# A change to a kernel

A Trainium2 kernel in raw Bass for eight cores. Each change is traced through the code before it is run; then its result is given, and at the end why.

## The inputs

From the reference program:

~~~python
D_MODEL = 1024
BATCH = 2
SEQ = 16384
DEPTH = 2
DEC_BATCH = 8
DEC_SEQ = 16
PAST_LEN = 1024
CHUNK = 64
WINDOW = 128
N_WIN_CHUNKS = WINDOW // CHUNK
HEAD_DIM = 64
N_Q_HEADS = 8
N_KV_HEADS = 2
GROUP = N_Q_HEADS // N_KV_HEADS
ATTN_WIDTH = N_Q_HEADS * HEAD_DIM
KV_WIDTH = N_KV_HEADS * HEAD_DIM
POOL_WINDOWS = (2, 4, 8, 16)
N_POOL_GROUPS = 4
POOL_WIDTH = 512
POOL_GROUP_DIM = POOL_WIDTH // N_POOL_GROUPS
POOL_MAXW = max(POOL_WINDOWS)
POOL_HIST = POOL_MAXW - 1
N_BRANCHES = 2
IN_WIDTH = ATTN_WIDTH + 2 * KV_WIDTH + POOL_WIDTH + N_BRANCHES * D_MODEL
D_FF = 2816
CONV_WIDTH = 3
CONV_HIST = CONV_WIDTH - 1
EPS = 1e-6
NEG_INF = -1e30
kernel_name = "hybrid_streaming_swa_pool_convffn_step"
def setup_inputs(seed: int = 0) -> dict:
    key = jax.random.key(seed)
    ks = jax.random.split(key, 24)
    def nrm(k, shape, scale):
        return jax.random.normal(k, shape, jnp.float32) * scale
    return {
        'x_prompt': nrm(ks[0], (BATCH, SEQ, D_MODEL), 1.0),
        'x_sample': nrm(ks[1], (DEC_BATCH, DEC_SEQ, D_MODEL), 1.0),
        'cache_k': nrm(ks[2], (DEPTH, DEC_BATCH, WINDOW, N_KV_HEADS, HEAD_DIM), 1.0),
        'cache_v': nrm(ks[3], (DEPTH, DEC_BATCH, WINDOW, N_KV_HEADS, HEAD_DIM), 1.0),
        'state_pool': nrm(ks[4], (DEPTH, DEC_BATCH, POOL_HIST, POOL_WIDTH), 1.0),
        'state_conv': nrm(ks[5], (DEPTH, DEC_BATCH, CONV_HIST, 2 * D_FF), 1.0),
        'norm_mix': 1.0 + nrm(ks[6], (DEPTH, D_MODEL), 0.05),
        'w_in': nrm(ks[7], (DEPTH, D_MODEL, IN_WIDTH), D_MODEL ** -0.5),
        'q_norm': 1.0 + nrm(ks[8], (DEPTH, HEAD_DIM), 0.05),
        'k_norm': 1.0 + nrm(ks[9], (DEPTH, HEAD_DIM), 0.05),
        'sinks': nrm(ks[10], (DEPTH, N_Q_HEADS), 1.0),
        'w_pool': nrm(ks[11], (DEPTH, N_POOL_GROUPS, POOL_GROUP_DIM, POOL_GROUP_DIM), POOL_GROUP_DIM ** -0.5),
        'pool_scale': 1.0 + nrm(ks[12], (DEPTH, POOL_WIDTH), 0.05),
        'w_br_attn': nrm(ks[13], (DEPTH, ATTN_WIDTH, D_MODEL), ATTN_WIDTH ** -0.5),
        'w_br_pool': nrm(ks[14], (DEPTH, POOL_WIDTH, D_MODEL), POOL_WIDTH ** -0.5),
        'gate_bias': nrm(ks[15], (DEPTH, N_BRANCHES, D_MODEL), 0.01),
        'w_out': nrm(ks[16], (DEPTH, D_MODEL, D_MODEL), D_MODEL ** -0.5),
        'norm_ffn': 1.0 + nrm(ks[17], (DEPTH, D_MODEL), 0.05),
        'w_up': nrm(ks[18], (DEPTH, D_MODEL, 2 * D_FF), D_MODEL ** -0.5),
        'conv_w': nrm(ks[19], (DEPTH, CONV_WIDTH, 2 * D_FF), CONV_WIDTH ** -0.5),
        'conv_b': nrm(ks[20], (DEPTH, 2 * D_FF), 0.01),
        'w_down': nrm(ks[21], (DEPTH, D_FF, D_MODEL), D_FF ** -0.5),
    }
~~~

## The kernel

This version passes the check below. Parts that the changes do not touch are left out, as marked.

~~~python
from contextlib import ExitStack
import numpy as np
import concourse.bass as bass
import concourse.mybir as mybir
from concourse.bass_utils import run_bass_kernel_spmd
F32 = mybir.dt.float32
BF16 = mybir.dt.bfloat16
ACTF = mybir.ActivationFunctionType
ALU = mybir.AluOpType
NCORES = 8
D = 1024
KT = 8
OWN = 4096
HALO = 384
TS = 16
TP = HALO + OWN
TT = TP + TS
EPS = 1e-6
DFF = 2816
NCH = 44
NJ = 22
PVL = 222
NXS = 4
NWS = 12
NFG = 9
FW = 480
# ... lines 27 to 33 stand in the diff
        self.out = None
        self.ins = ()
        self.kw = {}
    def _take(self, what, kw, *names):
        self.what, self.out, self.ins, self.kw = what, kw["out"], [kw[n] for n in names if n in kw], kw
    def matmul(self, **kw):
        self._take("matmul", kw, "lhsT", "rhs")
    def transpose(self, **kw):
        self._take("transpose", kw, "in_")
    def activation(self, **kw):
# ... lines 44 to 50 left out
    def tensor_copy(self, **kw):
        self._take("tensor_copy", kw, "in_")
# ... lines 53 to 56 left out
    def memset(self, out, value):
        self._take("memset", {"out": out})
def _free(ap):
    return int(np.prod(ap.shape[1:]))
TABLE_OF = {ACTF.Gelu: "gelu", ACTF.Tanh: "tanh", ACTF.Ln: "log", ACTF.Exp: "log"}
TO_PE, TO_OTHER, DRAIN, TABLE = 144, 100, 160, 1280
SWITCH, RUN_PV = 100, 580.0
DMA_START, DMA_END, DMA_RATE = 1400, 600, 280.0
def _estimate(op):
    p = _Probe()
    op.fn(p)
    n = _free(p.out)
# ... lines 69 to 75 stand in the diff
    if op.eng == "pe":
        if p.what == "transpose":
            return 56.0
        n = _free(p.ins[1])
        if p.ins[1].dtype == F32:
            return n * 4 / 2.4
        c = max(n / 2.4 + 2.5, 25.0)
        return c * 0.76 if p.ins[0].shape[0] == 64 and n >= 256 else c
    if op.eng == "act":
        op.table = TABLE_OF.get(p.kw["func"])
        return n * 0.835 + (260 if psum and "bias" in p.kw else 165)
    if op.eng == "dve":
        op.shared = len(p.ins) == 2 and not psum
        if p.what == "tensor_copy" and p.ins[0].dtype == BF16:
            return n * 0.5 + 160
        return n / 0.96 + 165
    op.shared = True
    return n * (2.2 if p.what == "tensor_tensor" else 1.0) + 100
class Sched:
    ENGS = ["pe", "act", "dve", "pool", "sp"]
    def __init__(self, nc, es, nsem=4):
        self.nc = nc
        self.es = es
        self.ops = []
# ... lines 100 to 102 left out
        for e in self.ENGS:
# ... lines 104 to 109 left out
    def region(self, res, lo, hi, phase):
        for other, (l2, h2, p2) in self.ranges.items():
            if p2 != phase and lo < h2 and l2 < hi:
                self.over.setdefault(res, []).append(other)
                self.over.setdefault(other, []).append(res)
        self.ranges[res] = (lo, hi, phase)
    def op(self, eng, fn, reads=(), writes=()):
        o = _Op()
        o.alias = tuple(dict.fromkeys(x for r in writes for x in self.over.get(r, ())))
        o.eng = eng; o.fn = fn; o.reads = tuple(reads); o.writes = tuple(writes)
        o.kind = "op"; o.stream = None; o.is_output = False
        o.waits = []; o.signal = False; o.sig = None; o.K = None; o.epoch = self.epoch
        o.gidx = len(self.ops)
        o.chain = None
        o.span = None
        o.half = False
        self.ops.append(o)
        return o
    def dma(self, eng, fn, reads=(), writes=(), stream=None, is_output=False, chain=None):
        o = self.op(eng, fn, reads, writes)
        o.chain = chain
        o.kind = "dma"
        o.stream = stream
        o.is_output = is_output
        if stream not in self.stream_sem:
            self.stream_sem[stream] = self.es.enter_context(self.nc.semaphore(f"dsem_{stream}"))
            self.stream_cnt[stream] = 0
        o.sidx = self.stream_cnt[stream]
        self.stream_cnt[stream] += 1
        if is_output:
            self.out_streams.add(stream)
        return o
    def _edges(self):
# ... lines 143 to 145 left out
        for op in self.ops:
            deps = {}
            for r in op.reads:
# ... lines 149 to 151 left out
                if r.startswith("ps"):
                    for rd in readers.get(r, ()):
                        if rd.eng != op.eng:
                            deps[rd] = True
            for wr in op.writes + op.alias:
                w = last_writer.get(wr)
                if w is not None:
                    deps[w] = True
                for rd in readers.get(wr, ()):
                    if rd is not op:
                        deps[rd] = True
            if op.kind == "dma":
                prev = stream_last.get(op.stream)
# ... lines 165 to 167 left out
                c = op.chain
                while c is not None:
                    deps.pop(c, None)
                    c = c.chain
            for r in op.reads:
                readers.setdefault(r, []).append(op)
            for wr in op.writes:
                last_writer[wr] = op
                readers[wr] = []
            op.preds = list(deps)
    def arrange(self):
        self._edges()
        since = {e: [] for e in self.ENGS}
        for op in self.ops:
            op.cost = _estimate(op)
            op.succ = []
            op.after = [] if op.chain is None else [op.chain]
            if op.kind == "dma" or op.eng == "sp":
                op.after += since[op.eng]
                since[op.eng] = [op]
            else:
# ... lines 189 to 200 stand in the diff
                if p.kind != "dma" and p.eng == "pe" and op.eng == "pe":
                    t = max(t, p.start + p.cost)
                else:
                    t = max(t, p.end + (TO_PE if op.eng == "pe" else TO_OTHER))
# ... lines 205 to 225 stand in the diff
            pend[e].remove(pick)
            op = pick[2]
            if op.table is not None and op.table != table:
                t += TABLE
                table = op.table
            if e == "pe" and op.half != halves:
                t += SWITCH
                halves = op.half
            op.start = t
            if op.shared:
# ... lines 236 to 249 stand in the diff
        readers = {}
        stream_last = {}
        eng_ops = {e: [] for e in self.ENGS}
        eng_K = {e: {} for e in self.ENGS}
        for op in self.ops:
            deps = {}
            for r in op.reads:
                w = last_writer.get(r)
                if w is not None:
                    deps[w] = "raw"
                if r.startswith("ps"):
                    for rd in readers.get(r, ()):
                        if rd.eng != op.eng and rd not in deps:
                            deps[rd] = "rar"
            for wr in op.writes:
                w = last_writer.get(wr)
                if w is not None and w not in deps:
                    deps[w] = "waw"
                for rd in readers.get(wr, ()):
                    if rd is not op and rd not in deps:
                        deps[rd] = "war"
            for al in op.alias:
                w = last_writer.get(al)
                if w is not None and w not in deps:
                    deps[w] = "waw"
                for rd in readers.get(al, ()):
                    if rd is not op and rd not in deps:
                        deps[rd] = "war"
            if op.kind == "dma":
                prev = stream_last.get(op.stream)
# ... lines 280 to 282 left out
                c = op.chain
                while c is not None:
                    deps.pop(c, None)
                    c = c.chain
            for r in op.reads:
# ... lines 288 to 321 left out
        for e in self.ENGS:
            for op in eng_ops[e]:
                if op.kind == "dma":
                    op.sig = (self.stream_sem[op.stream], 16 * (op.sidx + 1), 16)
                elif op.signal:
                    sem = self.eng_sems[e][op.epoch % self.nsem]
                    c = cnt.get(id(sem), 0) + 1
# ... lines 329 to 331 left out
    def emit(self):
# ... lines 333 to 335 left out
        def run(eh, name):
            for op in eng_ops[name]:
                for Dp in op.waits:
                    eh.wait_ge(Dp.sig[0], Dp.sig[1])
                ins = op.fn(eh)
                if op.sig is not None:
                    ins.then_inc(op.sig[0], op.sig[2])
# ... lines 343 to 345 left out
        with nc.Block() as block:
            @block.tensor
            def _(e):
                run(e, "pe")
            @block.scalar
            def _(e):
                run(e, "act")
            @block.vector
            def _(e):
                run(e, "dve")
            @block.gpsimd
            def _(e):
                run(e, "pool")
            @block.sync
            def _(e):
                run(e, "sp")
class Banks:
# ... lines 363 to 366 left out
        self.busy = set()
    def get(self):
        free = [b for b in range(self.n) if b not in self.busy]
        b = min(free, key=lambda x: self.rel[x])
        self.busy.add(b)
        return b
    def pair(self):
# ... lines 374 to 387 left out
UNITS = MIX_UNITS + FFN_UNITS
NU = len(UNITS)
UIDX = {n: i for i, (n, _) in enumerate(UNITS)}
def build_nc():
    nc = bass.Bass("TRN2", target_bir_lowering=False)
    def din(name, shape, dt=F32):
        return nc.dram_tensor(name, list(shape), dt, kind="ExternalInput").ap()
    def dout(name, shape, dt=F32):
        return nc.dram_tensor(name, list(shape), dt, kind="ExternalOutput").ap()
    xT = din("xT", [KT, 128, TT])
    x0p = din("x0p", [4, 128, 2, HALO + TS])
    wun = din("wun", [2 * NU, 128, 4096])
    wpt_d = din("wpt", [2, 128, 512])
    pvec = din("pvec", [128, 2 * PVL])
    expA_d = din("expA", [128, 8, 128])
    expB_d = din("expB", [128, 8, 128])
    invc_d = din("invc", [128, 4, 16])
    ident_d = din("ident", [128, 128])
    hv_d = din("hv", [128, 1])
    ckT_d = din("ckT", [2, 128, 128])
    cktm_d = din("cktm", [2, 128, 128])
    cv_d = din("cv", [2, 128, 2, 64])
    sph_d = din("sph", [2, 128, 4, 16])
# ... lines 411 to 422 left out
    x1 = nc.dram_tensor("x1", [KT, 128, TT], F32, kind="Internal").ap()
    wb = nc.dram_tensor("wb", [2 * NU, 128, 4096], BF16, kind="Internal").ap()
    es = ExitStack()
    with es:
        S = Sched(nc, es)
# ... lines 428 to 431 left out
        def alloc(name, shape, dt, phase="c"):
# ... lines 433 to 440 left out
        pv = sb("pv", [128, 2 * PVL], F32)
        hgb = sb("hgb", [128, 32], F32)
        esink = sb("esink", [128, 16], F32)
        epst = sb("epst", [128, 1], F32)
        hvt = sb("hvt", [128, 1], F32)
        invc = sb("invc_s", [128, 4, 16], F32)
# ... lines 447 to 449 left out
        hists = [sb(f"hists{l}", [128, NCH, 2], F32) for l in range(2)]
        xs = [sb(f"xsl{i}", [128, 2, 512], F32) for i in range(NXS)]
# ... lines 452 to 458 left out
        def su(phase, name, shape, dt, res=None):
# ... lines 460 to 466 left out
        wt = {}
        for n, sz in MIX_UNITS:
# ... lines 469 to 474 left out
        for n, sz in FFN_UNITS[:11]:
# ... lines 476 to 478 left out
        for n, sz in FFN_UNITS[11:]:
            wt[n] = su("f", "w_" + n, [128, sz], BF16)
        actT = su("f", "actT", [128, NJ, FW], BF16, [(f"actT{j}", j * FW * 2, (j + 1) * FW * 2) for j in range(NJ)])
        corr = su("f", "corr", [128, NCH, 2], F32)
        ctmp = su("f", "ctmp", [128, NCH], F32)
# ... lines 484 to 509 left out
        srt = [over(f"srt{i}", f"tg0{i}", 0, [128, 512], F32, "b", [(f"srt{i}", 0, 2048)]) for i in range(2)]
        sq = [over(f"sq{i}", f"tg1{i}", 0, [128, 512], BF16, "b", [(f"sq{i}", 0, 1024)]) for i in range(2)]
        expAB = [su("m", f"exp{i}", [128, 8, 128], F32) for i in range(2)]
        wpt = [su("m", f"wpt{l}", [128, 512], BF16) for l in range(2)]
        kcache = su("m", "kcache", [128, 128], BF16)
        Vcache = su("m", "Vcache", [128, 2, 66], BF16)
        sph = su("m", "sph", [128, 4, 16], F32)
        kg0 = su("m", "kg0", [128, HALO + TS], BF16)
        Vg0 = su("m", "Vg0", [128, 3, 2, 66], BF16, rows("Vg0_", 3, 264))
        Vsam = su("m", "Vsam", [128, 2, 66], BF16)
# ... lines 520 to 546 left out
        psb = es.enter_context(nc.psum_tensor("psb", [128, 8, 512], F32))
        def pr(*bs):
            return [f"ps{b}" for b in bs]
        def pvc(l, off, n=1):
            return pv[:, l * PVL + off: l * PVL + off + n]
        OFF_G = [0, 8]; OFF_GB = 16; OFF_PS = 32
        OFF_CW = [36, 80, 124]; OFF_CB = 168; OFF_GQ = 212; OFF_GK = 213; OFF_SK = 214
        def mm(out, lhsT, rhs, start, stop, reads, writes):
            S.op("pe", lambda e: e.matmul(out=out, lhsT=lhsT, rhs=rhs, start=start, stop=stop), reads=reads, writes=writes)
        def mm_run(mms, reads, writes, span, half=False):
            def run(e):
                for (out, lhsT, rhs, start, stop) in mms:
                    ins = e.matmul(out=out, lhsT=lhsT, rhs=rhs, start=start, stop=stop)
                return ins
            o = S.op("pe", run, reads=reads, writes=writes)
            o.span, o.half = span, half
        def act(out, in_, func, reads, writes, **kw):
            S.op("act", lambda e: e.activation(out=out, in_=in_, func=func, **kw), reads=reads, writes=writes)
        def tt(eng, out, a, b, op, reads, writes):
            S.op(eng, lambda e: e.tensor_tensor(out=out, in0=a, in1=b, op=op), reads=reads, writes=writes)
        def stt(out, a, s, b, op0, op1, reads, writes):
            S.op("dve", lambda e: e.scalar_tensor_tensor(out=out, in0=a, scalar=s, in1=b, op0=op0, op1=op1),
                 reads=reads, writes=writes)
        def copy(eng, out, in_, reads, writes):
            S.op(eng, lambda e: e.tensor_copy(out=out, in_=in_), reads=reads, writes=writes)
        def dma(out, in_, reads, writes, stream, is_output=False, eng="sp", chain=None):
            return S.dma(eng, lambda e: e.dma_start(out=out, in_=in_), reads=reads, writes=writes, stream=stream,
                         is_output=is_output, chain=chain)
        wseq = {"n": 0}
        def wres(n):
            return [f"w_brp{g}" for g in range(4)] if n == "brp" else ["w_" + n]
        def load_first(n, after=()):
            i = UIDX[n]
            sz = UNITS[i][1]
            st = f"wf{wseq['n'] % NWS}"
# ... lines 582 to 588 stand in the diff
                sz = UNITS[UIDX[n]][1]
                st = f"w{wseq['n'] % NWS}"
                wseq["n"] += 1
                dma(wt[n][:, 0:sz], wb[i, :, 0:sz], [f"wb{i}"], wres(n), st, eng="act")
        castq = [(0, n) for n, _ in FFN_UNITS] + [(1, n) for n, _ in UNITS]
        def cast_next():
            if castq:
                l, n = castq.pop(0)
                i = l * NU + UIDX[n]
# ... lines 598 to 610 stand in the diff
        def res_none(pair, t, n):
            return []
        chunks = {"xm0": [], "xm1": [], "x1": []}
        def res_of(nm):
            def f(pair, t, n):
                out = []
                for (lo, hi, tag) in chunks[nm]:
                    if t < hi and lo < t + n:
                        out.append(f"{nm}_{tag}_{pair}")
                assert out
                return out
            return f
        class NormJob:
            def __init__(self, src, src_res, segs, dst, dres, l, ni, zero=None, lead0=0, keep=None):
                self.keep = keep
                self.src, self.src_res, self.segs, self.dst, self.dres = src, src_res, segs, dst, dres
                self.l, self.ni, self.zero, self.lead0 = l, ni, zero, lead0
# ... lines 628 to 634 stand in the diff
                    if packed is not None:
                        src = packed[p, :, :, A:B]
# ... lines 637 to 645 stand in the diff
                    k = 2 * p + h
                    if self.keep is not None:
                        X, xr, b = self.keep[0][:, k, A:B], f"{self.keep[1]}{p}", k % 3
                    else:
                        i = self.slot[p]
                        X, xr, b = xs[i][:, h, A:B], f"xs{i}", 0 if k == 0 else 1 + k % 2
                    if self.keep is not None and self.keep[2] is not None and h == 1:
                        tt("dve", sqx[b][:, A:B], X, X, ALU.mult, [xr], [f"sqx{b}"])
                    else:
                        act(sqx[b][:, A:B], X, ACTF.Square, [xr], [f"sqx{b}"])
                    if self.keep is None:
                        if k > 0:
                            tt("pool", sqx[0][:, A:B], sqx[0][:, A:B], sqx[b][:, A:B], ALU.add, ["sqx0", f"sqx{b}"], ["sqx0"])
                        continue
                    if k == 0:
                        self.bk = PB.get()
                    mm(psb[:, self.bk, A:B], onesf[:, :], sqx[b][:, A:B], k == 0, k == KT - 1, ["onesf", f"sqx{b}"], pr(self.bk))
            def stat_end(self):
                if self.keep is not None:
                    return
                A, B = self.A, self.B
                copy("pool", nhl[:, 0, A:B], sqx[0][:, A:B], ["sqx0"], ["nh"])
                tt("pool", nhl[:, 1, A:B], sqx[0][:, A:B], nhl[:, 0, A:B], ALU.subtract, ["sqx0", "nh"], ["nl"])
            def root(self):
                A, B = self.A, self.B
                if self.keep is not None:
                    bk = self.bk
                else:
                    bk = PB.get()
                    mm(psb[:, bk, A:B], ones[:, :], nhl[:, 0, A:B], True, False, ["nh", "ones"], pr(bk))
                    mm(psb[:, bk, A:B], ones[:, :], nhl[:, 1, A:B], False, True, ["nl", "ones"], pr(bk))
                self.bk = bk
                act(psb[:, bk, A:B], psb[:, bk, A:B], ACTF.Ln, pr(bk) + ["epst"], pr(bk), bias=epst[:, 0:1], scale=1.0)
                act(psb[:, bk, A:B], psb[:, bk, A:B], ACTF.Exp, pr(bk), pr(bk), scale=-0.5)
            def scale(self, p):
                A, B = self.A, self.B
                if self.keep is not None:
                    X, o, xr = self.keep[0], 2 * p, f"{self.keep[1]}{p}"
                else:
                    i = self.slot[p]
                    X, o, xr = xs[i], 0, f"xs{i}"
                if p == 0 and self.lead0:
                    S.op("dve", lambda e: e.memset(self.dst[:, :, 0:self.lead0], 0.0), writes=[f"{self.dres}_{k}" for k in range(KT)])
# ... lines 689 to 695 stand in the diff
                for p in range(4):
                    self.load(p)
            def scales(self):
                for p in range(4):
                    self.scale(p)
        class MG:
            pass
        def homes(g):
            b = g.par
            g.off = 0
# ... lines 706 to 708 left out
            g.eD = (dT[b], [f"dT{b}_{j}" for j in range(4)])
            g.eM = (mixT, "mixT")
            g.q = (qT, [f"qT{j}" for j in range(4)])
        def mixer_groups(l):
# ... lines 713 to 725 left out
            g.kv = (kg0, "kg0", Vg0, "Vg0_")
# ... lines 727 to 729 left out
            for t in range(1, nt):
                q0 = max(g.C0 - t * 128, 0)
                g.att.append(dict(col=t * 128 + q0, n=128 - q0, q0=q0, nkc=128,
                                  kp=(kg0[:, (t - 1) * 128:t * 128], "kg0"), vp=(Vg0[:, t - 1], f"Vg0_{t - 1}"),
# ... lines 734 to 748 left out
            for i in range(1, OWN // 512 + 1):
# ... lines 750 to 755 left out
                g.kv = (kT[b], f"kT{b}", Vw[b], f"Vw{b}_")
# ... lines 757 to 759 left out
                for t in range(4):
                    if t > 0:
                        kp, vp = (kT[b][:, (t - 1) * 128:t * 128], f"kT{b}"), (Vw[b][:, t - 1], f"Vw{b}_{t - 1}")
                    elif i == 1:
                        kp, vp = (kg0[:, (nt - 1) * 128:nt * 128], "kg0"), (Vg0[:, nt - 1], f"Vg0_{nt - 1}")
                    else:
                        kp, vp = (kT[1 - b][:, 384:512], f"kT{1 - b}"), (Vw[1 - b][:, 3], f"Vw{1 - b}_3")
                    g.att.append(dict(col=t * 128, n=128, q0=0, nkc=128, kp=kp, vp=vp,
                                      kc=(kT[b][:, t * 128:(t + 1) * 128], f"kT{b}"), vc=(Vw[b][:, t], f"Vw{b}_{t}")))
# ... lines 769 to 773 left out
        qkst = {"n": 0, "pend": None}
        def qk_flush():
            if qkst["pend"] is None:
                return
            l, bk, a, b_, gain_off, dests, s = qkst["pend"]
            qkst["pend"] = None
            bk2 = PB.get()
            mm(psb[:, bk2, a:b_], bones[:, :], sq[s][:, a:b_], True, True, [f"sq{s}", "bones"], pr(bk2))
            act(srt[s][:, a:b_], psb[:, bk2, a:b_], ACTF.Ln, pr(bk2) + ["epst"], [f"srt{s}"], bias=epst[:, 0:1], scale=1.0)
            PB.put(bk2)
# ... lines 784 to 790 stand in the diff
            X, xr = G.X
            for k in range(KT):
                mm(psb[:, bk, a:G.N], w[:, k, c * 128:(c + 1) * 128], X[:, k, a:G.N], k == 0, k == KT - 1, [wr, f"{xr}_{k}"], pr(bk))
            qk_flush()
            s = qkst["n"] % 2
            qkst["n"] += 1
            act(sq[s][:, a:G.N], psb[:, bk, a:G.N], ACTF.Square, pr(bk), [f"sq{s}"])
            qkst["pend"] = (l, bk, a, G.N, gain_off, dests, s)
        def wv(n, k):
            sz = dict(UNITS)[n]
            return wt[n][:, 0:sz].rearrange("p (k c) -> p k c", k=k)
# ... lines 802 to 810 left out
        def b_values(l, G, lo=0, hi=9):
            X, xr = G.X
            vb, vr = G.kv[2:4]
            vt = [(c, 128, vb[:, t, :, 0:64], f"{vr}{t}", t) for t, c in enumerate(G.tiles)]
            if G.samp is not None:
                vt.append((G.samp, TS, Vsam[0:TS, :, 0:64], "Vsam", None))
            for (c, n, dst, rn, t) in vt[lo:hi]:
                v_tile(X, xr, c, n, dst, rn, vs_o[l, 128 - TS:128, :] if t is None else vo_o[l] if G.last and t == 3 else None)
        def b_pool(l, G, j):
            X, xr = G.X
            wp = wv("pin", 8)
            P0 = 0 if G.own else G.C0 - 16
            bk = PB.get()
            for k in range(KT):
                mm(psb[:, bk, P0:G.N], wp[:, k, j * 128:(j + 1) * 128], X[:, k, P0:G.N], k == 0, k == KT - 1, ["w_pin", f"{xr}_{k}"], pr(bk))
# ... lines 826 to 881 left out
        def v_tile(X, xr, c, n, dst, rn, o):
# ... lines 883 to 886 left out
            src = psb[0:n, bk, 0:128]
# ... lines 888 to 892 left out
        def stage_B_small(l, G):
            X, xr = G.X
# ... lines 895 to 903 left out
            src = psb[:, bk, 0:4 * npi].rearrange("p (j c) -> p j c", j=4)
# ... lines 905 to 938 left out
            v_tile(X, xr, G.samp, TS, Vsam[0:TS, :, 0:64], "Vsam", vs_o[l, 128 - TS:128, :])
            qk_flush()
            copy("dve", xnS[:, :, :], X[:, :, C0:N], [f"{xr}_{k}" for k in range(KT)], [f"xnS_{k}" for k in range(KT)])
        def window(G, j, r, n, col, bk, b0):
# ... lines 943 to 954 left out
            c0 = 0
            flat = G.i < 3 and G.samp is None
            if G.own and G.i == 1:
                tt("dve", cur[:, 16:32], cur[:, 16:32], invc[:, j, :], ALU.mult, [cr, "invc"], [cr])
                tt("dve", G.eD[0][:, j, col:col + 16], cur[:, 16:32], pinb[r][:, 16:32], ALU.subtract, [cr, f"pinb{r}"], [dr])
                c0 = 16
# ... lines 961 to 1003 left out
        def att_T(l, G, a):
# ... lines 1005 to 1007 left out
            for j in range(4):
                S.op("pe", lambda e, j=j: e.transpose(out=pT[:, j, 0:n], in_=atok[ab][0:n, j * 128:(j + 1) * 128], identity=ident[0:n, 0:n]),
                     reads=[f"atok{ab}", "ident"], writes=pr(bk))
            copy("dve", G.eA[0][:, :, col - G.off:col - G.off + n], pT[:, 0:4, 0:n], pr(bk), G.eA[1])
            PB.put(bk)
        def att_steps(l, *Gs):
            A = [(G, a) for G in Gs for a in G.att]
            steps = []
            for i in range(len(A) + 2):
                st = []
# ... lines 1018 to 1025 left out
        def att_spread(l, G):
            A = G.att
# ... lines 1028 to 1034 left out
        def stage_E(l, G, m):
            C0, N = G.C0, G.N
            X, xr = G.eX
# ... lines 1038 to 1044 left out
            src = [G.eA, G.eD]
# ... lines 1046 to 1065 left out
        def out_mm(w, wr, c, src, sres, ks, K, bk, C0, N, O=0):
            for k in ks:
                mm(psb[:, bk, C0:N], w(k)[:, c * 128:(c + 1) * 128], src[:, k, C0 - O:N - O], k == 0, k == K - 1, [wr(k), f"{sres}{k}"], pr(bk))
        def stage_F(l, G):
            C0, N = G.C0, G.N
            src, sr = (xT, res_none) if l == 0 else (x1, res_of("x1"))
# ... lines 1072 to 1077 left out
            for h in range(2):
# ... lines 1079 to 1084 left out
                for c in range(4):
# ... lines 1086 to 1097 left out
                    stt(xs[i][:, hh, C0:N], psb[:, bks[c], C0:N], 0.5, xs[i][:, hh, C0:N], ALU.mult, ALU.add,
                        pr(bks[c]) + [f"xs{i}"], [f"xs{i}"])
                    PB.put(bks[c])
                    if hh == 1:
                        d = None
                        for (a, b, t) in G.rsegs:
                            d = dma(xm[l][2 * p:2 * p + 2, :, t:t + b - a].rearrange("k p t -> p k t"), xs[i][:, :, a:b],
                                [f"xs{i}"], [f"xm{l}_{G.i}_{p}"], f"xs{i}", True, chain=d)
            for (a, b, t) in G.rsegs:
                chunks[f"xm{l}"].append((t, t + b - a, f"{G.i}"))
        def ffn_groups(l):
            first = 192 if l == 0 else HALO
            total = TP - first + TS + 2
            n = -(-total // NFG)
# ... lines 1112 to 1114 left out
            for i in range(NFG):
# ... lines 1116 to 1121 left out
                g.NN = g.n + (TS + 2 if g.samp else 0)
                g.NP = g.NN + 2
                g.nsegs = [(0, g.n + 2, t - 2)]
                g.osegs = [(0, g.n, t)]
                if g.samp:
                    g.nsegs.append((g.n + 4, g.n + 4 + TS, TP))
                    g.osegs.append((g.n + 2, g.n + 2 + TS, TP))
                g.zero = (g.n + 2, g.n + 4) if g.samp else None
                t += g.n
                gs.append(g)
            assert t == TP
            return gs
        def ffn_norm(l, g):
            return NormJob(xm[l], res_of(f"xm{l}"), g.nsegs, xn0, "xn0", l, 1, zero=g.zero)
# ... lines 1136 to 1145 stand in the diff
            def flush():
                for (j, u) in pend:
                    act(ug[u][:, 0:NN], ug[u][:, 0:NN], ACTF.Gelu, [f"ug{u}"], [f"ug{u}"])
                    tt("dve" if j >= NJ - 2 else "pool", actT[:, j, 0:NN], ug[u][:, 0:NN], uv[u][:, 0:NN], ALU.mult,
                       [f"ug{u}", f"uv{u}"], [f"actT{j}"])
                pend.clear()
            for j in range(NJ):
                f, pi = j // 2, j % 2
                w = wv(f"up{f}", 8)
                u = j % 3
                for half, (c, ub, ur) in enumerate(((j, ug[u], f"ug{u}"), (NJ + j, uv[u], f"uv{u}"))):
                    bk = PB.get()
# ... lines 1158 to 1164 stand in the diff
                    if g.samp:
# ... lines 1166 to 1172 stand in the diff
                    if half == 1:
                        flush()
                pend.append((j, u))
                mid(j)
            flush()
            if g.last:
                dma(co_o[l], hpo[:, :, :], ["hpo"], [], "misc_out", True)
            if g.samp:
                dma(cs_o[l], hso[:, :, :], ["hso"], [], "misc_out", True)
        def ffn_down(l, g, before_batch, extra=None):
            NN = g.NN
            slots = {}
            out, onm = (x1, "x1") if l == 0 else (yT_o, None)
            def rload(p):
                slots[p] = xload(xm[l], res_of(f"xm{l}"), p, g.osegs)
            w = lambda k: wt[f"dn{k // 4}"][:, (k % 4) * 1024:(k % 4 + 1) * 1024]
            wr = lambda k: f"w_dn{k // 4}"
            for h in range(2):
                bks = [PB.get() for _ in range(4)]
                parts = (range(0, 16), range(16, NJ)) if h == 0 else (range(0, NJ),)
                for pi_, ks in enumerate(parts):
                    for c in range(4):
                        m = h * 4 + c
                        out_mm(w, wr, m, actT, "actT", ks, NJ, bks[c], 0, NN)
                        if h == 0 and pi_ == 0 and c == 0:
                            before_batch()
                            if extra is not None:
                                extra.loads()
# ... lines 1201 to 1246 left out
        def mix_norm(l, G, keep=None):
            src, sr = (xT, res_none) if l == 0 else (x1, res_of("x1"))
            return NormJob(src, sr, G.nsegs, G.X[0], G.X[1], l, 0, lead0=G.lead0, keep=keep)
        def fold_pool(l, g):
            br = wv("brp", 4)
            bks = [PB.get(), PB.get()]
            for h in range(2):
                mm(psb[:, bks[h], :], wpt[l][:, g * 128:(g + 1) * 128], br[:, g, h * 512:(h + 1) * 512], True, True,
                   [f"wpt{l}", f"w_brp{g}"], pr(bks[h]))
            act(br[:, g, 0:512], psb[:, bks[0], :], ACTF.Copy, pr(bks[0]), [f"w_brp{g}"])
            copy("dve", br[:, g, 512:1024], psb[:, bks[1], :], pr(bks[1]), [f"w_brp{g}"])
            PB.put(*bks)
        def v_ones():
            for b in range(2):
                S.op("pool", lambda e, b=b: e.memset(Vw[b][:, :, :, 64:66], 1.0), writes=[f"Vw{b}_{t}" for t in range(4)])
        nj0 = mix_norm(0, mg[0][0], keep=(xst0, "xst0_", x0p))
        nj1 = mix_norm(0, mg[0][1], keep=(xst1, "xst1_", None))
        wraw = [(atok32[:, :], "atok32"), (atok32[:, :], "atok32")]
        def tables(l, after=()):
            if l == 1:
                dma(sph[:], sph_d[l], [], ["sph"], "c5")
            dma(expAB[0][:], expA_d, list(after), ["exp0"], "c2")
            dma(expAB[1][:], expB_d, [], ["exp1"], "c3")
            dma(wraw[l][0], wpt_d[l], [], [wraw[l][1]], "c8")
            dma(kcache[:], ckT_d[l], [], ["kcache"], "c6", eng="pool")
            S.op("pool", lambda e: e.memset(Vcache[:], 1.0), writes=["Vcache"])
            dma(Vcache[:, :, 0:64], cv_d[l], [], ["Vcache"], "c7", eng="pool")
            S.op("pool", lambda e: e.memset(Vsam[:, :, 64:66], 1.0), writes=["Vsam"])
            v_ones()
            S.op("pool", lambda e: e.tensor_copy(out=Vg0[:, :, :, 64:66].rearrange("p t g e -> p (t g) e"),
                                                 in_=hvt[:, 0:1].unsqueeze(1).to_broadcast([128, 6, 2])),
                 reads=["hvt"], writes=[f"Vg0_{t}" for t in range(3)])
        def pool_map(l):
# ... lines 1280 to 1306 stand in the diff
        nj0.scales()
        b_keys(0, G0)
        b_values(0, G0)
        copy("dve", pS0[:, :, 0:16], sph[:, :, :], ["sph"], ["pS0"])
        for j in range(4):
# ... lines 1312 to 1318 stand in the diff
        ast["eng"] = "pool"
        b_keys(0, G1)
# ... lines 1321 to 1329 stand in the diff
        steps0 = att_steps(0, G0, G1)
        for j in range(4):
            b_pool(0, G1, 3 - j)
            b_query(0, G1, j)
            nj2.stat(j)
            if j > 0:
                for st in steps0.pop(0):
                    st()
        nj2.stat_end()
        b_stores(0, G0)
        for l in range(2):
            dma(hists[l][:], scT_d[l], [], [f"hists{l}"], "c5")
        for l in range(2):
            dma(vs_o[l, 0:128 - TS, :], cv_d[l, TS:128].rearrange("s g d -> s (g d)"), [], [], "misc_out", True)
            dma(kcp_o[l], cktm_d[l, TS:128, :], [], [], "misc_out", True)
        FFN_AFTER = {0: ["up2"], 1: ["up3"], 2: ["up4"], 3: ["up5"]}
        MIX_AFTER = {i: [n] for i, (n, _) in enumerate(MIX_UNITS)}
# ... lines 1347 to 1349 left out
        for l in range(2):
            S.epoch += 1
            gs, fs = mg[l], fg[l]
            if l == 0:
                nj2.root()
                nj2.scales()
                stage_B(0, G2, steps0[0:5])
                load_first("out1")
                for g in range(4):
                    fold_pool(0, g)
                for st in steps0[5]:
                    st()
                assert len(steps0) == 6
                i0 = 0
            else:
                tables(1)
# ... lines 1366 to 1420 left out
            for i, g in enumerate(fs):
                S.epoch += 1
                end = g.last and l == 0
# ... lines 1424 to 1528 left out
def kernel(x_prompt, x_sample, cache_k, cache_v, state_pool, state_conv,
# ... lines 1530 to 1533 left out
    wun = _pack_units(f(w_in), f(w_br_attn), f(w_br_pool), f(w_out), f(w_up), f(w_down))
    wpt = np.ascontiguousarray(f(w_pool).transpose(0, 3, 1, 2)).reshape(2, 128, 512)
    pvt = _pack_vec(f(norm_mix), f(norm_ffn), f(gate_bias), f(pool_scale), f(conv_w), f(conv_b), f(q_norm), f(k_norm), f(sinks))
    expA, expB, ident, inv_any, inv_first = _const_tables()
    B = x_prompt.shape[0]
    in_maps = []
    for c in range(NCORES):
# ... lines 1541 to 1547 left out
        sph = np.zeros((2, 128, 4, 16), np.float32)
# ... lines 1549 to 1590 left out
~~~

## The check

Each version is built for the chip and then run in the instruction-level simulator with its race detector on. The run must end, and the outputs must be finite and agree with the reference within bounds. A version can fail by a data race, a semaphore race, a deadlock, NaN or inf, wrong values, a read of memory that it has not written, or a refusal by the build. The simulator fills memory that was never written with NaN and refuses most reads of bytes that still belong to an earlier tile.

## Change 1, to the kernel above

~~~diff
--- before.py
+++ after.py
@@ -27,7 +27,7 @@
 class _Op:
     __slots__ = ("eng", "fn", "reads", "writes", "kind", "stream", "is_output", "eidx", "sidx",
                  "waits", "signal", "sig", "K", "epoch", "gidx", "chain", "alias",
-                 "preds", "after", "succ", "left", "cost", "table", "size", "shared", "start", "end", "span", "half")
+                 "preds", "after", "succ", "left", "cost", "table", "size", "shared", "start", "end", "span", "half", "then")
 class _Probe:
     def __init__(self):
         self.what = None
@@ -69,7 +69,7 @@
     op.table, op.size, op.shared = None, 0, False
     psum = any(r[0:2] == "ps" and r[2:].isdigit() for r in op.reads)
     if op.kind == "dma":
-        op.size = max(int(np.prod(x.shape)) * (4 if x.dtype == F32 else 2) for x in (p.out, p.ins[0]))
+        op.size = max([int(np.prod(x.shape)) * (4 if x.dtype == F32 else 2) for x in (p.out, p.ins[0])] + [65536])
         return 600.0 if op.eng == "pool" else 50.0
     if op.span is not None:
         return op.span
@@ -189,12 +189,18 @@
                 since[op.eng].append(op)
         for op in self.ops:
             op.left = len(op.preds) + len(op.after)
-            for p in op.preds + op.after:
+            op.then = []
+        for op in self.ops:
+            for p in op.preds:
                 p.succ.append(op)
+            for p in op.after:
+                p.then.append(op)
         free = {e: 0.0 for e in self.ENGS}
         pend = {e: [] for e in self.ENGS}
-        table, busy, halves = None, {}, False
+        table, halves = None, False
         lock = {"dve": 0.0, "pool": 0.0}
+        queues = {}
+        now = 0.0
         def released(op):
             t = 0.0
             for p in op.preds:
@@ -205,21 +211,43 @@
             for p in op.after:
                 t = max(t, p.start + p.cost)
             pend[op.eng].append((t, op.gidx, op))
-        def serve(queue, t, size):
-            t = max(t + DMA_START, busy.get(queue, 0.0))
-            ends = sorted(u for q, u in busy.items() if q != queue and u > t)
-            left = float(size)
-            while ends and t + left * (1 + len(ends)) / DMA_RATE > ends[0]:
-                left -= (ends[0] - t) * DMA_RATE / (1 + len(ends))
-                t = ends.pop(0)
-            busy[queue] = t + left * (1 + len(ends)) / DMA_RATE
-            return busy[queue] + DMA_END
+        def done(ops):
+            for q in ops:
+                q.left -= 1
+                if q.left == 0:
+                    released(q)
+        def moved(limit):
+            nonlocal now
+            while True:
+                live = [q for q in queues.values() if q and q[0][0] <= now]
+                later = min((q[0][0] for q in queues.values() if q and q[0][0] > now), default=None)
+                total = sum(q[0][3] for q in live)
+                step = min((q[0][1] * total / (DMA_RATE * q[0][3]) for q in live), default=None)
+                if step is None and later is None:
+                    return None
+                until = now + step if step is not None and (later is None or now + step <= later) else later
+                if until + DMA_END > limit:
+                    return None
+                for q in live:
+                    q[0][1] -= (until - now) * DMA_RATE * q[0][3] / total
+                now = until
+                for q in live:
+                    if q[0][1] <= 1e-6:
+                        op = q.pop(0)[2]
+                        op.end = now + DMA_END
+                        if q:
+                            q[0][0] = max(q[0][0], now)
+                        return op
         for op in self.ops:
             if op.left == 0:
                 released(op)
         order = []
-        while len(order) < len(self.ops):
-            t, e = min((max(free[e], min(x[0] for x in pend[e])), i) for i, e in enumerate(self.ENGS) if pend[e])
+        while len(order) < len(self.ops) or any(queues.values()):
+            t, e = min(((max(free[e], min(x[0] for x in pend[e])), i) for i, e in enumerate(self.ENGS) if pend[e]), default=(1e12, 0))
+            op = moved(t)
+            if op is not None:
+                done(op.succ)
+                continue
             e = self.ENGS[e]
             half = e == "pe" and halves
             pick = min((x for x in pend[e] if x[0] <= t), key=lambda x: (half and not x[2].half, x[1]))
@@ -236,14 +264,13 @@
                 t = max(t, lock["pool" if e == "dve" else "dve"])
                 lock[e] = t + op.cost
             free[e] = t + op.cost
-            op.end = t + op.cost + (DRAIN if e == "pe" else 0)
+            order.append(op)
             if op.kind == "dma":
-                op.end = serve(e, free[e], op.size)
-            order.append(op)
-            for q in op.succ:
-                q.left -= 1
-                if q.left == 0:
-                    released(q)
+                queues.setdefault(e, []).append([free[e] + DMA_START, float(op.size), op, 2.0 if e == "pool" else 1.0])
+            else:
+                op.end = t + op.cost + (DRAIN if e == "pe" else 0)
+                done(op.succ)
+            done(op.then)
         self.ops = sorted(order, key=lambda o: (o.start, o.gidx))
     def _analyze(self):
         last_writer = {}
@@ -582,7 +609,7 @@
             wseq["n"] += 1
             h = sz // 2
             c = dma(wt[n][:, 0:h], wun[i, :, 0:h], list(after), wres(n), st, eng="pool")
-            dma(wt[n][:, h:sz], wun[i, :, h:sz], [], wres(n), st, eng="pool", chain=c)
+            dma(wt[n][:, h:sz], wun[i, :, h:sz], list(after), wres(n), st, eng="pool", chain=c)
         def load_w(l, *ns):
             for n in ns:
                 i = l * NU + UIDX[n]
@@ -598,13 +625,13 @@
                 sz = UNITS[UIDX[n]][1]
                 dma(wb[i, :, 0:sz], wun[i, :, 0:sz], [], [f"wb{i}"], f"cast{len(castq) % 4}", eng="pool")
         xst = {"n": 0}
-        def xload(src, src_res, pair, segs, zero=None):
+        def xload(src, src_res, pair, segs, zero=None, eng="sp"):
             i = xst["n"] % NXS
             xst["n"] += 1
             c = None
             for (a, b, t) in segs:
                 c = dma(xs[i][:, :, a:b], src[2 * pair:2 * pair + 2, :, t:t + b - a].rearrange("k p t -> p k t"),
-                        src_res(pair, t, b - a), [f"xs{i}"], f"xs{i}", chain=c)
+                        src_res(pair, t, b - a), [f"xs{i}"], f"xs{i}", chain=c, eng=eng)
             if zero is not None:
                 S.op("pool", lambda e: e.memset(xs[i][:, :, zero[0]:zero[1]], 0.0), writes=[f"xs{i}"])
             return i
@@ -628,7 +655,7 @@
                 self.A = min(s[0] for s in segs)
                 self.B = max(s[1] for s in segs)
                 self.slot = {}
-            def load(self, p, after=()):
+            def load(self, p, after=(), eng="sp"):
                 if self.keep is not None:
                     t, nm, packed = self.keep
                     A, B = self.A, self.B
@@ -637,9 +664,9 @@
                     else:
                         (a, b, c), = self.segs
                         src = self.src[2 * p:2 * p + 2, :, c:c + b - a].rearrange("k p t -> p k t")
-                    dma(t[:, 2 * p:2 * p + 2, A:B], src, list(after), [f"{nm}{p}"], f"{nm}{p}")
+                    dma(t[:, 2 * p:2 * p + 2, A:B], src, list(after), [f"{nm}{p}"], f"{nm}{p}", eng=eng)
                     return
-                self.slot[p] = xload(self.src, self.src_res, p, self.segs, self.zero)
+                self.slot[p] = xload(self.src, self.src_res, p, self.segs, self.zero, eng)
             def stat(self, p):
                 A, B = self.A, self.B
                 for h in range(2):
@@ -689,7 +716,7 @@
                 for h in range(2):
                     k = 2 * p + h
                     stt(self.dst[:, k, A:B], X[:, o + h, A:B], pvc(self.l, OFF_G[self.ni] + k, 1), psb[:, self.bk, A:B], ALU.mult, ALU.mult,
-                        [xr, "pv"] + pr(self.bk), [f"{self.dres}_{k}"])
+                        [xr, f"pv{self.l}"] + pr(self.bk), [f"{self.dres}_{k}"])
                 if p == 3:
                     PB.put(self.bk)
             def loads(self):
@@ -784,7 +811,7 @@
             act(srt[s][:, a:b_], srt[s][:, a:b_], ACTF.Exp, [f"srt{s}"], [f"srt{s}"], scale=-0.5)
             for (lo, hi, dst, rn) in dests:
                 stt(dst, psb[:, bk, lo:hi], pvc(l, gain_off, 1), srt[s][:, lo:hi], ALU.mult, ALU.mult,
-                    pr(bk) + [f"srt{s}", "pv"], [rn])
+                    pr(bk) + [f"srt{s}", f"pv{l}"], [rn])
             PB.put(bk)
         def qk_job(l, G, w, wr, c, a, gain_off, dests):
             bk = PB.get()
@@ -1136,10 +1163,10 @@
         def ffn_corr(l):
             cw0, cw1 = pvc(l, OFF_CW[0], NCH), pvc(l, OFF_CW[1], NCH)
             hs = hists[l]
-            tt("pool", corr[:, :, 0], hs[:, :, 0], cw0, ALU.mult, [f"hists{l}", "pv"], ["corr"])
-            tt("pool", ctmp[:, :], hs[:, :, 1], cw1, ALU.mult, [f"hists{l}", "pv"], ["ctmp"])
+            tt("pool", corr[:, :, 0], hs[:, :, 0], cw0, ALU.mult, [f"hists{l}", f"pv{l}"], ["corr"])
+            tt("pool", ctmp[:, :], hs[:, :, 1], cw1, ALU.mult, [f"hists{l}", f"pv{l}"], ["ctmp"])
             tt("pool", corr[:, :, 0], corr[:, :, 0], ctmp[:, :], ALU.add, ["corr", "ctmp"], ["corr"])
-            tt("pool", corr[:, :, 1], hs[:, :, 1], cw0, ALU.mult, [f"hists{l}", "pv"], ["corr"])
+            tt("pool", corr[:, :, 1], hs[:, :, 1], cw0, ALU.mult, [f"hists{l}", f"pv{l}"], ["corr"])
         def ffn_up(l, g, mid):
             NN, NP = g.NN, g.NP
             pend = []
@@ -1158,7 +1185,7 @@
                     for k in range(KT):
                         mm(psb[:, bk, 0:NP], w[:, k, half * 256 + pi * 128:half * 256 + (pi + 1) * 128], xn0[:, k, 0:NP],
                            k == 0, k == KT - 1, [f"w_up{f}", f"xn0_{k}"], pr(bk))
-                    act(ub[:, 0:NN], psb[:, bk, 2:NP], ACTF.Identity, pr(bk) + ["pv"], [ur],
+                    act(ub[:, 0:NN], psb[:, bk, 2:NP], ACTF.Identity, pr(bk) + [f"pv{l}"], [ur],
                         bias=pvc(l, OFF_CB + c, 1), scale=pvc(l, OFF_CW[2] + c, 1))
                     if g.last:
                         act(hpo[:, c, :], psb[:, bk, g.n:g.n + 2], ACTF.Copy, pr(bk), ["hpo"])
@@ -1166,7 +1193,7 @@
                         act(hso[:, c, :], psb[:, bk, NP - 2:NP], ACTF.Copy, pr(bk), ["hso"])
                     for tap, sh in ((1, 1), (0, 0)):
                         stt(ub[:, 0:NN], psb[:, bk, sh:sh + NN], pvc(l, OFF_CW[tap] + c, 1), ub[:, 0:NN], ALU.mult, ALU.add,
-                            pr(bk) + [ur, "pv"], [ur])
+                            pr(bk) + [ur, f"pv{l}"], [ur])
                     if g.samp:
                         tt("pool", ub[:, g.n + 2:g.n + 4], ub[:, g.n + 2:g.n + 4], corr[:, c, :], ALU.add, [ur, "corr"], [ur])
                     PB.put(bk)
@@ -1280,27 +1307,53 @@
             for g in range(4):
                 S.op("dve", lambda e, l=l, g=g: e.tensor_scalar(out=wpt[l][:, g * 128:(g + 1) * 128], in0=wraw[l][0][:, g * 128:(g + 1) * 128],
                                                                 scalar1=pvc(l, OFF_PS + g, 1), scalar2=None, op0=ALU.mult),
-                     reads=[wraw[l][1], "pv"], writes=[f"wpt{l}"])
+                     reads=[wraw[l][1], f"pv{l}"], writes=[f"wpt{l}"])
         G0, G1, G2 = mg[0][0:3]
         nj2 = mix_norm(0, G2)
         ast["eng"] = "dve"
-        nj0.loads()
-        dma(pv[:], pvec, [], ["pv"], "c0")
-        nj1.loads()
-        dma(hvt[:], hv_d, [], ["hvt"], "c1")
-        dma(invc[:], invc_d, [], ["invc"], "c4")
-        dma(sph[:], sph_d[0], [], ["sph"], "c5")
+        nj0.load(0, eng="sp")
+        nj0.load(2, eng="sp")
+        dma(hvt[:], hv_d, [], ["hvt"], "c1", eng="sp")
+        dma(pv[:, 0:PVL], pvec[:, 0:PVL], [], ["pv0"], "c0", eng="sp")
+        nj1.load(0, eng="sp")
+        nj1.load(2, eng="sp")
+        dma(invc[:], invc_d, [], ["invc"], "c4", eng="sp")
+        dma(sph[:], sph_d[0], [], ["sph"], "c5", eng="sp")
+        dma(wraw[0][0], wpt_d[0], [], [wraw[0][1]], "c8", eng="sp")
+        dma(pv[:, PVL:], pvec[:, PVL:], [], ["pv1"], "c0", eng="sp")
+        dma(expAB[0][:], expA_d, [], ["exp0"], "c2", eng="sp")
+        dma(expAB[1][:], expB_d, [], ["exp1"], "c3", eng="sp")
+        nj2.load(2, eng="sp")
+        nj2.load(3, eng="sp")
+        nj0.load(1, eng="act")
+        nj0.load(3, eng="act")
+        nj1.load(1, eng="act")
+        nj1.load(3, eng="act")
+        nj2.load(1, eng="act")
+        nj2.load(0, eng="act")
         for (t, r, v) in ((onesf, "onesf", 1.0 / D), (epst, "epst", EPS), (ones, "ones", 1.0 / D), (bones, "bones", 0.0)):
             S.op("dve", lambda e, t=t, v=v: e.memset(t[:], v), writes=[r])
         for h in range(2):
             S.op("dve", lambda e, h=h: e.memset(bones[h * 64:(h + 1) * 64, h * 64:(h + 1) * 64], 1.0 / 64), writes=["bones"])
+        S.op("pool", lambda e: e.memset(Vcache[:], 1.0), writes=["Vcache"])
         load_first("kv")
         load_first("pin")
-        load_first("q")
+        load_first("q", ["xst1_3"])
         dma(ident[:], ident_d, [], ["ident"], "c_ident", eng="pool")
-        tables(0, ["w_pin"])
-        for n in ("brp", "bra", "eg0", "eg1", "eg2", "eg3", "out0"):
-            load_first(n)
+        dma(kcache[:], ckT_d[0], [], ["kcache"], "c6", eng="pool")
+        dma(Vcache[:, :, 0:64], cv_d[0], [], ["Vcache"], "c7", eng="pool")
+        load_first("brp")
+        load_first("eg0", ["xs3"])
+        load_first("bra")
+        load_first("eg1")
+        load_first("eg3")
+        load_first("out0")
+        load_first("eg2")
+        S.op("pool", lambda e: e.memset(Vsam[:, :, 64:66], 1.0), writes=["Vsam"])
+        v_ones()
+        S.op("pool", lambda e: e.tensor_copy(out=Vg0[:, :, :, 64:66].rearrange("p t g e -> p (t g) e"),
+                                             in_=hvt[:, 0:1].unsqueeze(1).to_broadcast([128, 6, 2])),
+             reads=["hvt"], writes=[f"Vg0_{t}" for t in range(3)])
         for p in range(4):
             nj0.stat(p)
         nj0.root()
@@ -1312,7 +1365,6 @@
             b_pool(0, G0, 3 - j)
         for p in range(4):
             nj1.stat(p)
-        nj2.loads()
         copy("dve", xE[:, :, :], xn0[:, :, G0.C0:G0.N], [f"xn0_{k}" for k in range(KT)], [f"xE_{k}" for k in range(KT)])
         nj1.root()
         nj1.scales()
@@ -1321,9 +1373,9 @@
         b_pool_sample(G0)
         b_values(0, G1)
         for l in range(2):
-            act(esink[:, l * 8:(l + 1) * 8], pvc(l, OFF_SK, 8), ACTF.Exp, ["pv"], ["esink"])
+            act(esink[:, l * 8:(l + 1) * 8], pvc(l, OFF_SK, 8), ACTF.Exp, [f"pv{l}"], ["esink"])
             S.op("dve", lambda e, l=l: e.tensor_scalar(out=hgb[:, l * 16:(l + 1) * 16], in0=pvc(l, OFF_GB, 16), scalar1=0.5, scalar2=None,
-                                                       op0=ALU.mult), reads=["pv"], writes=["hgb"])
+                                                       op0=ALU.mult), reads=[f"pv{l}"], writes=["hgb"])
         pool_map(0)
         for j in range(4):
             b_query(0, G0, j)
~~~

### Trace

1. The hunks in order.
 - `_Op` gains a slot `then`.
 - `_estimate` floors a DMA's `op.size` at 65536.
 - `arrange` splits `succ` into `succ` (from `preds`) and `then` (from `after`). `serve` and `busy` give way to `done`, `moved`, `queues` and `now`, so a DMA's successors are released when the modelled transfer ends.
 - `load_first`: the second half also reads `after`, on stream `wf*`.
 - `xload` and `NormJob.load` take `eng`.
 - `"pv"` becomes `pv0`/`pv1` in `scale`, `qk_flush`, `ffn_corr`, `ffn_up`, `pool_map`, `esink` and `hgb`.
 - Prologue: loads spread over sp and act, pv in two DMAs on `c0`, `tables(0, ...)` unrolled, weights reordered with `after` on `xst1_3` and `xs3`, and `nj2.loads()` moved ahead of the stats.

2. Names and counts in the list scheduler. `op.then = []` is set for every op in a first loop, before any append. `left = len(preds) + len(after)`. Each pred decrements through `done(op.succ)`, each `after` through `done(op.then)`. An op p that stands in both lists of a successor is counted twice and decremented twice. `now` is a local of `arrange` and `moved` declares it `nonlocal`. Removed `busy` had its uses only in `serve`. Closed.

3. Can `released` read an unset `end`? It reads `p.end` for preds. A compute op sets `op.end` before `done(op.succ)`. A DMA sets it in `moved`, and the main loop calls `done(op.succ)` after that return. For `after` it reads `p.start + p.cost`, both set before `done(op.then)`. Closed.

4. Does `moved` terminate? First trip by hand: sp issues a DMA at t=0, cost 50, so its head is ready at 1450 with size 65536 or more. With `live` empty and `later`=1450, `until`=1450; if 2050 exceeds the limit it returns None, otherwise `now`=1450. Next, `step` = 65536/280 = 234 when alone, `now`=1684, remainder 0, end=2284. With pool (weight 2) beside it, total is 3 and the sp step is 702 ns. Residue near `now`=5e6: half an ulp is about 5e-10 ns, times 280 about 1.3e-7 bytes, below the 1e-6 cut. A slightly negative remainder on a second head moves `now` back by far less than a nanosecond. When nothing is pending, t=1e12 forces a completion. At the end the loop runs while any queue is non-empty, and those DMAs are already in `order`. Closed.

5. Is the resulting order still legal? `self.ops = sorted(order, key=(start, gidx))`. A successor starts at `p.end` plus 100 or 144, or at `p.start + p.cost` for PE after PE, or after an `after` member's start plus cost. Costs are positive, so each pred sorts earlier. `_edges` covers raw, war, waw, alias and cross-engine PSUM reads, the same classes as `_analyze`. Every engine stream is then a restriction of one topological order, so waits cannot form a cycle, including pool's wait on act's load of `xst1_3`. Closed for deadlock.

6. Do two engines on one stream break the counts? `nj2.load(2)` takes slot 0 and `load(3)` slot 1 on sp; `load(1)` takes slot 2 and `load(0)` slot 3 on act. `self.slot[p]` records each, and `stat` and `scale` look it up. Streams xs2 and xs3 start on act and continue on sp. `sidx` follows creation order. `prev = stream_last.get(op.stream)` orders neighbours; the lines that store it as a dependency are left out. Independently, the next load into xs2 writes resource `xs2`, so it has a waw on the act DMA and a war on its readers. That orders the increments without the unseen lines.

7. Stream `c0` carries two DMAs with different resources, pv0 (target 16) and pv1 (target 32). Could a wait for 16 be met by a mixture? The Trainium skill's DMA page warns of exactly this when two transfers in flight share a semaphore. Here only the `prev` branch orders them, and its body is left out. The `chain` loop under it removes the chained predecessor from `deps`, which has a purpose for transfers without another overlap only if `prev` was put there. The version before already put sph and both hists DMAs on `c5`, with three distinct resources, and only this branch separates the two hists DMAs. The printed structure supports serialisation; the body stays unseen.

8. `load_first("eg0", ["xs3"])` makes a pool DMA a reader of xs3. A later write of xs3 has a war on it. Were only the first half a reader, the wait would be 16 on a semaphore to which both chained halves add, an ambiguous wait. The hunk gives the second half `list(after)`, so `readers["xs3"]` holds both and the stronger wait is 32. Whether the weaker wait of 16 is dropped lies in the omitted part. A comparable case is stage_F: chained `rsegs` DMAs both read `xs{i}` on one stream and the next load has a war on both, so a group with two segments already needs that merging. `xst1_3` for q is the same form. Both resources are written earlier in program order: `nj1.load(3)` forms `f"{nm}{p}"` = `xst1_3`, and the fourth xload fills xs3, both issued on act without depending on pool.

9. Who writes pv bytes before each read? `pvc(l, off, n)` spans `l*PVL + off`; the largest is 214+8=222=PVL, so layer l stays in half l. `pv[:, 0:PVL]` and `pv[:, PVL:]` cover all 444 columns. All printed readers use `pv{l}` or `pv{self.l}`. Is any old `"pv"` name left in omitted lines? Such a reader would have no writer and could race. The printed uses of gate bias and sinks go through `hgb` and `esink`, pool scale through `wpt`, all renamed. No printed reader keeps the old name.

10. The unrolled tables. sp writes hvt, invc, sph, wraw (`atok32`), exp0 and exp1, all float32 to float32, legal for HWDGE; kcache and Vcache are bf16 casts from float32 and stay on pool, which the Trainium skill's DMA page requires. Vcache: memset 1.0, then the `c7` DMA over columns 0:64, ordered by waw. Vsam, Vw and Vg0 ones are set before `b_values(0, G0)` in program order, and Vg0's copy reads `hvt`, loaded above. `pool_map(0)` reads `atok32` after its load. Each piece tables(0) held is present once.

11. Does the earlier `nj2` load overwrite something? Old code loaded nj2 after nj1's stats but before `nj1.scales()`, which reads xst1; so xs and xst1 do not share bytes in the passing kernel. For xst0, the old position was after `nj0.scales()` in program order. xs comes from `sb(...)`, the same helper as constants such as `pv`; the allocation of xst0 is left out. No printed line shows an overlap. Between the new loads and `nj2.stat`, no printed op writes xs0 to xs3.

12. The act queue now carries six loads first. They wait on nothing, and their waiters are nj0/nj1/nj2 stats. `since["act"]` is empty at that point, so no circular wait arises; step 5 covers any reordering.

13. Weighing. The scheduler rewrite keeps topological order, the resource split is complete in the printed code, and the moved loads have tracked readers. The riskiest new access is the pool DMA's read of xs3, closed by `list(after)` on the second half. Remaining doubt lies in xst0's placement and in an unseen `"pv"` reader. The forecast is a pass.

Verdict before the run: it passes the check (chance of passing: 81 in 100).

### Result

The version passed the check. It also gave the right result on a Trainium2 chip.

## Why change 1 passed

A near version failed with a semaphore race:

~~~text
SemaphoreRace: SP (I-35102) waits for semaphore $146 dsem_wf4 >= 16, which can be met by Pool (I-32343) (incremented it to 16) and also by Pool (I-32344) (incremented it to 32): on hardware the wait may pass after either.
~~~

From that version to this one:

~~~diff
--- before.py
+++ after.py
@@ -610,5 +610,5 @@
             h = sz // 2
             c = dma(wt[n][:, 0:h], wun[i, :, 0:h], list(after), wres(n), st, eng="pool")
-            dma(wt[n][:, h:sz], wun[i, :, h:sz], [], wres(n), st, eng="pool", chain=c)
+            dma(wt[n][:, h:sz], wun[i, :, h:sz], list(after), wres(n), st, eng="pool", chain=c)
         def load_w(l, *ns):
             for n in ns:
~~~

The place most likely to break was the pair of half-loads in `load_first`. Both DMAs sit on one stream `wf*`, and `chain=c` removes the first from the second's dependencies, so both can be in flight together, each adding 16. The change gives two `load_first` calls an `after`: `load_first("eg0", ["xs3"])` and `load_first("q", ["xst1_3"])`. Later `xload` calls, on sp by default, rewrite `xs3`; no printed line writes `xst1_3` again. Any later write of such a buffer must wait for its readers.

With `[]` on the second half, only the first half is a reader, so the wait is for 16. The near version's message shows that: SP waits for `dsem_wf4 >= 16`, which Pool's two increments, to 16 and to 32, can both meet. The fifth `load_first` call is `eg0` (kv, pin, q, brp, eg0), so if `wseq` starts at 0, as printed, `wf4` is its stream and the SP instruction is likely the next load into `xs3`.

With `list(after)` on both halves, the later write depends on both and must reach 32, which only both full increments give. The rule comes from the message; the Trainium skill's DMA page gives the hardware ground, since two transfers in flight on one semaphore can fill each other's count.

The trace in hindsight. Step 8 decided it: it named the wait of 16, the chained halves and `list(after)`. Step 5 holds for DMAs too, since `released` adds 100 or 144 to the `p.end` that `moved` sets. Step 12 is incomplete where it says "their waiters are nj0/nj1/nj2 stats": the scales read the same buffers, and the pool loads of q and eg0 wait for `xst1_3` and `xs3`, as steps 5 and 8 say; its conclusion stands. Steps 7 and 8 leaned on left-out lines for `prev` and for merging waits; step 9 on unseen `"pv"` readers; step 11 on the unseen allocation of `xst0`. The passing simulator run settles these for the simulator, and the chip run gave right results.

To carry over. When a chained pair of DMAs on one semaphore gains a read dependency so that a later write must wait for it, check that the last DMA of the chain is also recorded as a reader, so that the wait is for the full count.
